# A change to a kernel

A Trainium2 kernel in Tile. Each change is traced through the code before it is run; then its result is given, and at the end why.

## The inputs

From the reference program:

~~~python
D_MODEL = 2048
BATCH = 1
SEQ = 256
DEPTH = 2
CHUNK = 64
EXPAND = 2
D_INNER = EXPAND * D_MODEL
HEAD_DIM = 128
N_HEADS = D_INNER // HEAD_DIM
N_LEFT_CHUNKS = 8
BAND = (N_LEFT_CHUNKS + 1) * CHUNK
REL_CLIP = 256
N_REL = 2 * REL_CLIP + 1
Q_BLOCK = 128
N_A_LAYERS = DEPTH // 2
N_B_LAYERS = DEPTH - N_A_LAYERS
EPS = 1e-6
NEG_INF = -1e30
N_META = 16
D_MIX = D_MODEL
CONV_W = D_MIX // 4
CONV_K = 31
HEAD_DIM_2 = 64
N_HEADS_2 = (D_MIX // 2) // HEAD_DIM_2
N_KV = 4
GROUP = N_HEADS_2 // N_KV
ATT_W = N_HEADS_2 * HEAD_DIM_2
KV_W = N_KV * HEAD_DIM_2
WINDOW = 128
BLOCK = 128
ROT_DIM = HEAD_DIM_2 // 4
ROPE_THETA = 500000.0
LRU_W = D_MIX // 4
LRU_HEADS = 8
LRU_HEAD_DIM = LRU_W // LRU_HEADS
LRU_CONV_K = 4
LRU_C = 8.0
IN_WIDTHS = (CONV_W, CONV_W, CONV_W,
             ATT_W, KV_W, KV_W, ATT_W,
             LRU_W, LRU_W)
IN_TOTAL = sum(IN_WIDTHS)
OUT_IN = CONV_W + ATT_W + LRU_W
LN_EPS = 1e-5
DEEPNORM_ALPHA = (2.0 * DEPTH) ** 0.25
NEG_INF_2 = -1e30
def setup_inputs(seed=0):
    out = dict(first_inputs(seed))
    for name, value in second_inputs(seed + 1).items():
        if name != "x":
            out[name + "_2"] = value
    return out
def setup_inputs(seed=0):
    import zlib
    import numpy as np
    out = dict(_drawn_inputs(seed))
    spreads = {}
    factors = {'a_norm': 8.0,
     'a_rel_bias': 8.0,
     'kv_norm': 8.0,
     'f_w': 2.912,
     'b_norm': 8.0,
     'final_norm': 2.888,
     'ln_in_g_2': 2.863,
     'conv_dw_b_2': 8.0,
     'conv_ln_g_2': 52.633,
     'conv_ln_b_2': 52.553,
     'conv_pw_b_2': 38.531,
     'attn_sinks_2': 48.367,
     'lru_conv_b_2': 8.0,
     'lru_ba_2': 200.0,
     'lru_bx_2': 64.0,
     'ln_in_b_2': 4.008}
    for name, (base, spread) in spreads.items():
        noise = np.random.default_rng([zlib.crc32(name.encode()), seed]).standard_normal(out[name].shape)
        drawn = base * np.exp(spread * noise) if base else spread * noise
        out[name] = __import__('jax').numpy.asarray(drawn.astype(out[name].dtype))
    for name, factor in factors.items():
        out[name] = (out[name] * factor).astype(out[name].dtype)
    return out
~~~

## The kernel

This version passes the check below. Parts that the changes do not touch are left out, as marked.

~~~python
import math
from contextlib import ExitStack
import numpy as np
import concourse.bass as bass
import concourse.tile as tile
from concourse import mybir
from concourse._compat import with_exitstack
F32 = mybir.dt.float32
F32R = mybir.dt.float32r
AF = mybir.ActivationFunctionType
ALU = mybir.AluOpType
AX = mybir.AxisListType
PSUM = bass.MemoryType.PSUM
DRAM = bass.MemoryType.DRAM
P = 128
S = 256
NM = 16
L = S + NM
LW = L + 2
HS = 8 * LW
NFIRST = 16
NI = 3
FIN = [(0, 2), (2, 4), (6, 2), (8, 4), (12, 2), (14, 2)]
TAB = 2 * L + 128 + 416 + 16
FILL = 2500.0
# ... lines 26 to 31 stand in the diff
NH = 32
SC_A = 128.0 ** -0.5
SC_2 = 64.0 ** -0.5
NEG = -1.0e30
LOOK = 3
RAWB = 4
ALPHA = 4.0 ** 0.25
# ... lines 39 to 51 left out
class Estimate:
    SETS = {"Exp": "e", "Ln": "e", "Silu": "s", "Sigmoid": "g", "Sqrt": "q", "Tanh": "e"}
    def __init__(self):
        self.clk = {"pe": 0.0, "dve": 0.0, "act": 0.0, "dma": 0.0, "pool": 0.0}
        self.use, self.base, self.ring, self.act_set, self.done = {}, {}, {}, None, 0.0
    @staticmethod
    def box(ap):
# ... lines 59 to 61 left out
        lo = hi = f0
        for st, n in l[1:]:
            d = st * (n - 1)
            lo, hi = lo + min(d, 0), hi + max(d, 0)
        return ap.tensor.name, p0, p0 + l[0][1], lo, hi + 1
    def alloc(self, tag, bufs, t):
# ... lines 68 to 70 left out
        r.append(t.tensor.name)
    def start(self, eng, ins, outs, cost, lag=60.0):
        s = self.clk[eng]
        for aps, wr in ((ins, False), (outs, True)):
            for ap in aps:
                n, p0, p1, f0, f1 = self.box(ap)
                old = self.base.get(n)
                if wr and old is not None:
                    s = max([s] + [u[4] + lag for u in self.use.get(old, [])])
                for q0, q1, g0, g1, e, w, en in self.use.get(n, []):
# ... lines 81 to 83 left out
        for aps, wr in ((ins, False), (outs, True)):
            for ap in aps:
                n, p0, p1, f0, f1 = self.box(ap)
                u = self.use.setdefault(n, [])
                u.append((p0, p1, f0, f1, e, wr, eng))
                if len(u) > 160:
                    del u[:80]
        self.clk[eng] = self.last = e
        if eng != "pe" or cost > 0:
            self.done = max(self.done, e)
    def cost(self, eng, op, out, ins, k):
# ... lines 95 to 104 left out
        if eng == "act":
            t = 0.0
            f = k.get("func")
            f = self.SETS.get(getattr(f, "name", str(f)).split(".")[-1])
# ... lines 109 to 122 left out
class Lane:
    def __init__(self, est, eng, obj):
        self.est, self.eng, self.obj = est, eng, obj
    def __getattr__(self, op):
        fn = getattr(self.obj, op)
        def call(*a, **k):
            isap = lambda x: hasattr(x, "free_size")
            outs = [k[n] for n in ("out", "accum_out") if isap(k.get(n))]
# ... lines 131 to 133 left out
            est, e = self.est, self.eng
            est.start(e, ins, outs, est.cost(e, op, outs[0], ins, k))
            return fn(*a, **k)
        return call
class Pool:
    def __init__(self, est, pool, bufs=1):
        self.est, self.pool, self.bufs = est, pool, bufs
    def tile(self, shape, dtype, tag=None, name=None, **k):
        t = self.pool.tile(shape, dtype, **({"tag": tag} if tag else {}), name=name, **k)
        self.est.alloc((id(self), tag or name), k.get("bufs", self.bufs), t)
        return t
class Chunk:
    def __init__(self, mm, begin=None, evac=None, spawn=(), need=(), after=()):
        self.mm, self.begin, self.evac = mm, begin, evac
        self.spawn, self.need, self.after = spawn, need, after
class Prog:
    def __init__(self, nc, est, lanes, wstream, raw, hl):
        self.nc, self.est, self.ws, self.raw, self.hl = nc, est, wstream, raw, hl
        self.V, self.SA = lanes
        self.chunks, self.tasks, self.pending = [], [], []
        self.rawt, self.ht, self.loaded = {}, {}, 0
        self.ready, self.said, self.forced, self.later = {}, {}, False, []
    def add(self, c):
        self.chunks.append(c)
    def load(self, i):
        ci, h = divmod(i, 2)
        if ci >= len(self.chunks):
# ... lines 161 to 164 left out
    def ahead(self, i):
        while self.loaded <= i:
            self.load(self.loaded)
            self.loaded += 1
    def high(self, i):
        if i < 2 * len(self.chunks):
# ... lines 171 to 173 left out
    def low(self, i):
        if i < 2 * len(self.chunks):
# ... lines 176 to 178 left out
    def defer(self, f):
        self.later.append(f)
    def spawn(self, g):
        self.tasks.append(g)
        self.ready[g] = self.est.done
        return g
    def advance(self, g):
        keep, self.est.done = self.est.done, 0.0
        said = next(g, "end")
        if self.est.done:
            self.ready[g] = self.est.done
        self.est.done = max(keep, self.est.done)
        self.said[g] = said
        if said == "end":
            self.tasks.remove(g)
        return said
    def step(self, force=False):
        clk = self.est.clk
        late = []
        for g in list(self.tasks):
# ... lines 199 to 205 stand in the diff
                if self.advance(g) != "fill" or force:
                    break
    def force(self):
        self.forced = True
        self.step(True)
        self.forced = False
    def drain(self, names):
        n, named = 0, lambda: [g for g in self.tasks if g.gi_code.co_name in names]
        while named():
            e0 = dict(self.est.clk)
            for g in named():
                while g in self.tasks and self.advance(g) == "fill":
                    pass
            if e0 == self.est.clk:
                self.force()
            n += 1
            assert n < 2000, names
    def run(self):
# ... lines 224 to 228 left out
        for i in range(2 * len(self.chunks)):
            ci, h = divmod(i, 2)
            c = self.chunks[ci]
            self.high(i + LOOK + 1)
            self.low(i + LOOK)
            if h == 0:
                if c.need:
                    self.flush()
                    self.drain(c.need)
                if c.begin:
                    c.begin()
# ... lines 240 to 242 left out
            if h == 1:
                if c.evac:
                    self.pending.append(lambda c=c: (self.drain(c.after), c.evac()))
                for g in c.spawn:
                    self.pending.append(lambda g=g: self.spawn(g()))
        self.flush()
        self.forced = True
        while self.tasks:
            self.step(True)
    def flush(self):
        todo, self.pending, self.later = self.pending + self.later, [], []
        self.est.done = 0.0
# ... lines 255 to 257 left out
def hybrid_kernel(ctx: ExitStack, tc: tile.TileContext, A: dict, stop=None, dump=None):
# ... lines 259 to 262 left out
    rawp = ctx.enter_context(tc.tile_pool(name="rawp", bufs=RAWB))
    hlp = ctx.enter_context(tc.tile_pool(name="hlp", bufs=LOOK + 2))
    com = ctx.enter_context(tc.tile_pool(name="com", bufs=1))
    scope = ctx.enter_context(ExitStack())
    wk = scope.enter_context(tc.tile_pool(name="wk", bufs=1))
    pacc = ctx.enter_context(tc.tile_pool(name="pacc", bufs=3, space=PSUM))
    ps2 = scope.enter_context(tc.tile_pool(name="ps2", bufs=2, space=PSUM))
    ps1 = scope.enter_context(tc.tile_pool(name="ps1", bufs=1, space=PSUM))
    dram = ctx.enter_context(tc.tile_pool(name="dram", bufs=1, space=DRAM))
    est = Estimate()
    V, SA, TE, GP = (Lane(est, e, o) for e, o in (("dve", nc.vector), ("act", nc.scalar), ("pe", nc.tensor), ("pool", nc.gpsimd)))
    const, slot, com, wk, ps1 = (Pool(est, p) for p in (const, slot, com, wk, ps1))
    hlp, pacc, ps2 = Pool(est, hlp, LOOK + 2), Pool(est, pacc, 3), Pool(est, ps2, 2)
    prog = Prog(nc, est, (V, SA), A["wstream"], rawp, hlp)
# ... lines 277 to 279 left out
    def tk(b, kt, c0=0, c1=S):
        return b[kt // 8][:, kt % 8, c0:c1]
    X = new("s0", "X", F32)
# ... lines 283 to 300 left out
    st = {}
    def mm3(acc, wt, j, mH, mL, first, last):
        H, Lo, w = wt[:, 0], wt[:, 1], slice(128 * j, 128 * j + 128)
        TE.matmul(acc, H[:, w], mH, start=first, stop=False)
        TE.matmul(acc, H[:, w], mL, start=False, stop=False)
        TE.matmul(acc, Lo[:, w], mH, start=False, stop=last)
    def mm2(acc, wt, j, both, mH, first, last):
        w = slice(128 * j, 128 * j + 128)
        two = [lambda: TE.matmul(acc[:, 0:512], wt[:, 0, w], both, start=first, stop=last),
               lambda: TE.matmul(acc[:, 256:512], wt[:, 1, w], mH, start=False, stop=False)]
        for f in two if first else two[::-1]:
            f()
    def fchunk(src, evac, n=None, kt0=0, first=True, last=True, key="acc", **kw):
        def begin():
            if first:
                st[key] = pacc.tile([P, 512], F32, tag="acc", name="acc")
        def mm(h, wt):
            for j in range(8):
                kt = kt0 + 8 * h + j
                f, l = first and h == 0 and j == 0, last and h == 1 and j == 7
                if n is None:
                    mm2(st[key], wt, j, *src(kt), f, l)
                else:
                    mm3(st[key][:, :n], wt, j, *src(kt), f, l)
                if j < 7 and j % MID == MID - 1:
                    prog.step()
        def ev():
            evac(st_acc.pop())
        st_acc = []
        def mm_(h, wt):
            mm(h, wt)
            if h == 1 and last:
                st_acc.append(st[key])
        prog.add(Chunk(mm_, begin, ev if last else None, **kw))
    def new4(tags, name):
        return [slot.tile([P, 4, 2, LW], F32R, tag=t + c, name=name + t + c) for t in tags for c in "ab"]
    def part(b, kt, i, n=1):
        t = b[kt // 4]
        return t[:, kt % 4, i, :S] if n == 1 else t[:, kt % 4:kt % 4 + n, i, :S]
    def moving(b):
        return lambda kt: (b[kt // 4][:, kt % 4, :, :S], part(b, kt, 0))
    def vchunk(half, b, evac, **kw):
        def begin():
            if half == 0:
                st["v0"] = pacc.tile([P, 512], F32, tag="acc", name="accv0")
                st["v1"] = pacc.tile([P, 512], F32, tag="acc", name="accv1")
        def mm(h, wt):
            for j in range(4):
                kt = 8 * half + 4 * h + j
                w = slice(256 * j, 256 * j + 256)
                f, l = kt == 0, kt == 15
                for t in range(2):
                    a, k = st[f"v{t}"], slice(128 * t, 128 * t + 128)
                    two = [lambda: TE.matmul(a, part(b, kt, 0)[:, k], wt[:, :, w], start=f, stop=l),
                           lambda: TE.matmul(a[:, 256:512], part(b, kt, 1)[:, k], wt[:, 0, w], start=False, stop=False)]
                    for x in two if f else two[::-1]:
                        x()
        prog.add(Chunk(mm, begin, (lambda: evac(st["v0"], st["v1"])) if half == 1 else None, **kw))
    ssum = com.tile([P, L], F32, tag="ssum", name="ssum")
    def sq_acc(x, first, c0=NM, to=None):
        to = ssum if to is None else to
# ... lines 362 to 374 left out
    rs_b = wk.tile([P, S], F32, tag="rs_b", name="rs_b")
    rs_c = wk.tile([P, 2], F32, tag="rs_c", name="rs_c")
    def rms_stats():
        ps = ps2.tile([P, 512], F32, tag="s", name="ps_st")
        TE.matmul(ps[:, :S], ones, ssum[:, NM:], start=True, stop=True)
        for t in range(2):
            TE.matmul(ps[:, S + t:S + t + 1], ssum[:, NM + 128 * t:NM + 128 * t + 128], ones[:, 0:1], start=True, stop=True)
        yield
        SA.activation(out=rs_b, in_=ps[:, :S], func=AF.Sqrt, scale=1.0 / DM, bias=eps[:, 0:1])
        SA.activation(out=rs_c, in_=ps[:, S:S + 2], func=AF.Sqrt, scale=1.0 / DM, bias=eps[:, 0:1])
        V.reciprocal(out=rs_b, in_=rs_b)
        V.reciprocal(out=rs_c, in_=rs_c)
    def gsplit(name, kt, x, h, lo):
        g = par(name, kt)
        SA.activation(out=h, in_=x, func=AF.Copy, scale=g)
        V.scalar_tensor_tensor(out=lo, in0=x, scalar=g, in1=h.bitcast(F32), op0=ALU.mult, op1=ALU.subtract)
    hA = new4(("s1", "s2"), "hA")
    def prepare(i):
        if i == 0:
            prog.ahead(0)
            for k0 in (4, 8, 12):
                x_load(k0)
                if k0 == 4:
                    prog.ahead(1)
            prog.ahead(2)
            late_consts()
        for kt in range(*((0, 4), (4, 8), (8, 16))[i]) if i < 3 else ():
            gsplit("a_norm", kt, tk(X, kt, NM, L), part(hA, kt, 0), part(hA, kt, 1))
    prog.prepare = prepare
    def first_stats():
        sq = new("s3", "xsq", F32)
        part = [ssum[:, NM:], com.tile([P, L], F32, tag="sq", name="ssum1", bufs=SQB)[:, NM:]]
        for c in range(2):
            SA.activation(out=sq[c][:, :, NM:L], in_=X[c][:, :, NM:L], func=AF.Square)
            yield
            V.tensor_reduce(out=part[c], in_=sq[c][:, :, NM:L].rearrange("p k t -> p t k"), axis=AX.X, op=ALU.add)
        V.tensor_tensor(out=part[0], in0=part[0], in1=part[1], op=ALU.add)
        yield
        yield from rms_stats()
    cur = {}
    def both(acc, t=None, p=P):
        if t is None:
            t = wk.tile([P, S], F32, tag="evb", name="evb")[:p]
        V.tensor_copy(out=t, in_=acc[:p, S:])
        V.tensor_tensor(out=t, in0=acc[:p, :S], in1=t, op=ALU.add)
        return t
    def evq(i, scale):
        def f(acc):
            if i == 0:
                cur["q"] = wk.tile([P, 2, S], F32, tag="q", name="q")
            V.scalar_tensor_tensor(out=cur["q"][:, i], in0=both(acc), scalar=scale, in1=rs_b, op0=ALU.mult, op1=ALU.mult)
        return f
    def evk(i, key):
        def f(acc):
            if i == 0:
                cur[key] = wk.tile([P, 2, S], F32, tag=key, name=key)
            V.tensor_tensor(out=cur[key][:, i], in0=both(acc), in1=rs_b, op=ALU.mult)
        return f
    def evv(*acc):
        v = cur["v"] = wk.tile([P, 2, S], F32, tag="v", name="v")
        for t in range(2):
            both(acc[t], v[:, t])
        def scale():
            for t in range(2):
                SA.activation(out=v[:, t], in_=v[:, t], func=AF.Copy, scale=rs_c[:, t:t + 1])
            lo = split("vs", v[:, 0])
            prog.defer(lambda vs=cur["vs"]: (lo(), cur.update(vnew=(v, vs, est.last))))
        prog.defer(scale)
    def scores(i):
        q, k = cur["q"], cur["k"]
        s = ps2.tile([P, 512], F32, tag="s", name="s")
        TE.matmul(s[:, 0:128], q[:, i, 0:128], k[:, i, 0:128], start=True, stop=True)
        qs, ks = cur["qs"], cur["ks"]
# ... lines 448 to 453 left out
    def split(key, x):
        t = cur[key] = wk.tile([P, 2] + list(x.shape[1:]), F32R, tag=key, name=key)
# ... lines 456 to 480 left out
    def pv_mm(i, pt, v):
        o = ps2.tile([P, 512], F32, tag="o", name="o")
        d = slice(128 * i, 128 * i + 128)
        (v, vs), ps = v, cur["pts"]
# ... lines 485 to 487 left out
    def att_core(add, op):
        lo = [split("qs", cur["q"][:, :, 128:256]), split("ks", cur["k"])]
        yield
        for f in lo:
# ... lines 492 to 494 left out
        yield
        e0 = softmax(s0, *add[0], op)
        yield
        s1 = scores(1)
        t0 = transposes(e0)
        yield
# ... lines 501 to 507 stand in the diff
        t1 = transposes(e1)
        yield
        pt = pt_evac(t1)
        yield
        cur["o"] = o + [pv_mm(1, pt, v)]
    def bias_load(g):
        b = wk.tile([P, 2, S], F32, tag="bias", name="bias", bufs=2)
        t = A["rel"]
        src = bass.AP(tensor=t.tensor, offset=t.offset + 2 * g * 513 + 129, ap=[[1, P], [513, 2], [1, S]])
# ... lines 517 to 520 left out
    def att_a(g):
        def att_task():
            b = cur.pop("bias")
            if g + 1 < 16:
                cur["bias"] = bias_load(g + 1)
            yield from att_core([(b[:, i, 127::-1], b[:, i, 255::-1]) for i in range(2)], ALU.add)
        return att_task
    def gate_a(g):
        def gate_task():
            gt = cur["g"]
            SA.activation(out=gt, in_=gt, func=AF.Silu)
            yield
            while "o" not in cur:
                yield
            o = cur.pop("o")
# ... lines 536 to 538 left out
            for i in range(2):
                kt = (2 * g + i) % 16
                V.tensor_tensor(out=gt[:, i], in0=o[i][:, :S], in1=gt[:, i], op=ALU.mult)
                H = part(og[g // 8], kt, 0)
                SA.copy(out=H, in_=gt[:, i])
                V.tensor_tensor(out=part(og[g // 8], kt, 1), in0=gt[:, i], in1=H.bitcast(F32), op=ALU.subtract)
        return gate_task
    combm = com.tile([P, NM], F32, tag="combm", name="combm")
# ... lines 547 to 553 stand in the diff
        yield
        ps = ps1.tile([P, 512], F32, tag="t", name="ps_m")
        TE.matmul(ps[:, 0:NM], ones, r[:, 0], start=True, stop=True)
        yield
        SA.activation(out=r[:, 0], in_=ps[:, 0:NM], func=AF.Copy, scale=1.0 / DM)
        V.tensor_tensor(out=mt, in0=mt, in1=r[:, 0:1].to_broadcast([P, KT, NM]), op=ALU.subtract)
        for c in range(2):
# ... lines 561 to 569 left out
        V.reciprocal(out=combm, in_=combm)
    cur["bias"] = bias_load(0)
    st["fs"] = prog.spawn(first_stats())
    for g in range(16):
        mv = moving(hA)
        fchunk(mv, evq(0, SC_A))
        fchunk(mv, evq(1, SC_A))
# ... lines 577 to 584 stand in the diff
        vchunk(1, hA, evv)
        fchunk(mv, evk(0, "g"))
        fchunk(mv, evk(1, "g"), spawn=[gate_a(g)])
    def ogsrc(kt):
        return moving(og[kt // 16])(kt % 16)
    hkv, hb = [], []
    def add_to(x, acc):
        for a in (acc[:, :S], acc[:, S:]):
            V.tensor_tensor(out=x, in0=a, in1=x, op=ALU.add)
    def ev_x1(m):
        def f(acc):
            x = tk(X, m, NM, L)
            add_to(x, acc)
            if m == 0:
                hkv.extend(new4(("s1", "s2"), "hkv"))
            gsplit("kv_norm", m, x, part(hkv, m, 0), part(hkv, m, 1))
            sq_acc(x, m == 0)
        return f
    for m in range(0, 16, 2):
        for i in range(2):
            fchunk(ogsrc, None, last=False, key=f"acc{i}")
        for i in range(2):
            fchunk(ogsrc, ev_x1(m + i), kt0=16, first=False, key=f"acc{i}", need=("gate_task", "att_task") if m + i == 0 else (),
                   spawn=[rms_stats] if m + i == 15 else [])
    if stop == "A":
        prog.run()
        for c in range(2):
            nc.sync.dma_start(out=dump[:, 8 * c:8 * c + 8], in_=X[c][:, :, NM:L])
        return
    def hb_task():
# ... lines 615 to 621 stand in the diff
    def ev_f(acc):
        z = wk.tile([32, S], F32, tag="f0", name="fz")
        V.tensor_tensor(out=z, in0=both(acc, p=32), in1=rs_b[0:32], op=ALU.mult)
        cur["z"] = z
    def f_task():
        z = cur.pop("z")
        V.tensor_scalar(out=z, in0=z, scalar1=fb, scalar2=None, op0=ALU.add)
        y = wk.tile([32, S], F32, tag="f1", name="fy")
        u = wk.tile([32, S], F32, tag="f2", name="fu")
        w = wk.tile([32, S], F32, tag="f3", name="fw")
# ... lines 632 to 646 left out
        cur["cb"] = cum_load(0)
# ... lines 648 to 654 left out
    def cum_load(g):
        t = wk.tile([P, 2, S], F32, tag="bias", name="cb", bufs=2)
        nc.sync.dma_start(out=t, in_=cumd[2 * g:2 * g + 2, :].partition_broadcast(P))
        return t
    cmask = wk.tile([P, S], F32, tag="cmask", name="cmask")
    def att_b(g):
        def att_task():
            cb = cur.pop("cb")
            if g + 1 < 16:
                cur["cb"] = cum_load(g + 1)
            d = []
            for i in range(2):
                x = wk.tile([P, 384], F32, tag="dec", name="dec", bufs=2)
                c0, c1 = cumq[:, 0, 2 * g + i:2 * g + i + 1], cumq[:, 1, 2 * g + i:2 * g + i + 1]
                V.scalar_tensor_tensor(out=x[:, 0:128], in0=cb[:, i, 0:128], scalar=c0, in1=cmask[:, 128:], op0=ALU.subtract, op1=ALU.add)
                V.scalar_tensor_tensor(out=x[:, 128:], in0=cb[:, i], scalar=c1, in1=cmask, op0=ALU.subtract, op1=ALU.add)
                d.append(x)
            yield from att_core([(x[:, 0:128], x[:, 128:]) for x in d], ALU.subtract)
        return att_task
    ogf = {}
    ogb = {}
    def gate_b(g):
        def gate_task():
            gt = cur["g"]
            SA.activation(out=gt, in_=gt, func=AF.Silu)
            yield
            while "o" not in cur:
                yield
            o = cur.pop("o")
            if g % 8 == 0:
                ogf[g // 8] = new(("s5", "s6")[g // 8], "ogf", F32)
            for i in range(2):
# ... lines 687 to 700 stand in the diff
    kvsrc, bsrc = moving(hkv), moving(hb)
    fchunk(kvsrc, ev_f, after=("rms_stats",), spawn=[f_task, cm_load, hb_task])
# ... lines 703 to 712 stand in the diff
        return moving(ogb[kt // 16])(kt % 16)
    banks = [0.0] * 5
    def get():
        while not (banks and (prog.forced or min(banks) <= est.clk["pe"])):
            yield
        return bank()
    def bank():
        t = banks.pop(banks.index(min(banks)))
        b = B2["ps"].tile([P, 512], F32, tag="g", name="bank")
        est.use[b.tensor.name] = [(0, P, 0, 512, t, True, "")]
        return b
    def take():
        while not banks:
            prog.force()
        return bank()
    def put(b):
        banks.append(est.last)
# ... lines 730 to 734 left out
    def open_block2():
        scope.close()
        B2["ps"] = ctx.enter_context(tc.tile_pool(name="psg", bufs=5, space=PSUM))
        w = Pool(est, ctx.enter_context(tc.tile_pool(name="wk2", bufs=1)))
# ... lines 739 to 751 left out
    def boundary(gname, bname, c0, first, move, slots=None, last=False):
        S_ = {"todo": [], "c": False, "late": []}
        n = L - c0
        def shift_task():
            b = yield from get()
# ... lines 757 to 761 left out
        def fin(m):
            x = tk(X, m, c0, L)
            if first:
# ... lines 765 to 767 left out
            if move:
                y, h, lo, g = tk(X, m, 0, L), tk(B2["hH"], m, 0, L), tk(B2["hL"], m, 0, L), par(gname, m)
                SA.activation(out=h, in_=y, func=AF.Copy, scale=g)
                S_["late"].append(lambda: V.scalar_tensor_tensor(out=lo, in0=y, scalar=g, in1=h.bitcast(F32), op0=ALU.mult, op1=ALU.subtract))
            if last and m == 15:
# ... lines 773 to 775 left out
            S_["late"].append(sq_acc2(x, m == 0, c0, ssum))
            if m == 0:
                SA.copy(out=sumd[:, c0:], in_=x)
            else:
                S_["late"].append(lambda: V.tensor_tensor(out=sumd[:, c0:], in0=sumd[:, c0:], in1=x, op=ALU.add))
# ... lines 781 to 787 left out
        def post(m):
            if not (last and m == 15):
                run_late()
            x = tk(X, m, c0, L)
            if m == 0 and move:
                B2["hH"], B2["hL"] = new(slots[0], "dH"), new(slots[1], "dL")
                for c in range(2):
                    for j, nm in ((L, gname), (L + 1, bname)):
                        p = par(nm, 8 * c, 8).unsqueeze(2)
                        h, lo = B2["hH"][c][:, :, j:j + 1], B2["hL"][c][:, :, j:j + 1]
                        SA.copy(out=h, in_=p)
                        V.tensor_tensor(out=lo, in0=p, in1=h.bitcast(F32), op=ALU.subtract)
            if first:
                S_["late"].append(sq_acc2(x, m == 0, c0, B2["sx2"]))
            if m < 4:
                t = shift[:, c0:]
                if first and m == 0:
                    V.tensor_scalar(out=t, in0=x, scalar1=par("final", m), scalar2=None, op0=ALU.mult)
                elif first:
# ... lines 807 to 811 left out
                if m == 3:
                    S_["g"] = prog.spawn(shift_task())
            S_["todo"].append(m)
            if m > 3:
                while not S_["c"]:
                    prog.advance(S_["g"])
                for _ in range(16 if m == 15 else 2 if m % 3 == 2 else 1):
# ... lines 819 to 822 left out
            else:
                prog.spawn(late_task())
        return post
    def ln_stats(c0, first):
        def ln_task():
            n = L - c0
            b1 = yield from get()
            TE.matmul(b1[:, :n], ones, ssum[:, c0:], start=True, stop=True)
            b2 = yield from get()
            TE.matmul(b2[:, :n], ones, sumd[:, c0:], start=True, stop=True)
            b3 = None
            if first:
                b3 = yield from get()
# ... lines 836 to 844 left out
            if first:
# ... lines 846 to 852 left out
            if first:
# ... lines 854 to 867 left out
    def ev_x2(m):
        post = post_in
        def f(acc):
            if m == 0:
                open_block2()
            x = tk(X, m, NM, L)
            add_to(x, acc)
            post(m)
        return f
# ... lines 877 to 885 stand in the diff
        return
    def hsrc(c0):
        return lambda kt: (tk(B2["hH"], kt, c0, LW), tk(B2["hL"], kt, c0, LW))
    def carve(ap, off, n, w=L):
        return ap[:, off:off + n * w].rearrange("p (t n) -> p t n", n=w)
    def layer(l):
        cq = 0 if l == 0 else NM
        nq = L - cq
        T = {}
        F = {}
        def flag(f):
            F[f] = est.done
        def wait(*fs):
            while not all(f in F and (prog.forced or F[f] <= est.clk["pe"]) for f in fs):
                yield
# ... lines 901 to 949 left out
        def norm_task():
            comb, nb = T["ab"]
            late = None
            for m in range(16):
                x, g, b = tk(X, m, 0, L), par(gin, m), par(bin_, m)
                h, lo = tk(T["hH"], m, 0, L), tk(T["hL"], m, 0, L)
# ... lines 956 to 961 left out
                late = lambda x=x, h=h, lo=lo: V.tensor_tensor(out=lo, in0=x, in1=h.bitcast(F32), op=ALU.subtract)
# ... lines 963 to 965 left out
        def glu(i):
            def then():
                cv, sg = T["cv"], T["sg"]
                def f():
                    V.tensor_tensor(out=T["cpad"][:, i, 30:], in0=cv, in1=sg, op=ALU.mult)
                    flag(("c", i))
                prog.defer(f)
# ... lines 973 to 979 left out
        def conv_task():
            for i in (0, 2):
                yield from wait(("c", i), ("c", i + 1))
                for k in range(N_CONV):
                    for j in (i, i + 1):
                        o, x = T["cacc"][:, j, :nq], T["cpad"][:, j, k + cq:k + L]
# ... lines 986 to 995 left out
            b = yield from get()
# ... lines 997 to 1006 left out
            b = yield from get()
# ... lines 1008 to 1019 left out
            h, lo = T["caH"], T["caL"] = ca[:, 0:4], ca[:, 4:8]
# ... lines 1021 to 1026 left out
        def pw_mm(h, wt):
            acc = []
            for mo in range(2):
# ... lines 1030 to 1032 left out
                acc.append((2 * h + mo, a))
            def e():
                for i, a in acc:
                    y = T["cg"][:, i, cq:]
                    V.scalar_tensor_tensor(out=y, in0=a[:, :nq], scalar=par(f"pwb{l}", i), in1=y, op0=ALU.add, op1=ALU.mult)
                    put(a)
            prog.pending.append(e)
        def rot(x, c0, name):
            def rot_task():
                b = yield from get()
                TE.matmul(b[:, :L - c0], B2["R"], x[:, c0:], start=True, stop=True)
                yield
                t = B2["wk"].tile([P, L], F32, tag="rt", name="rt", bufs=2)[:, c0:]
                V.tensor_tensor(out=t, in0=b[:, :L - c0], in1=B2["Sn"][:, c0:], op=ALU.mult)
                put(b)
                V.tensor_tensor(out=x[:, c0:], in0=x[:, c0:], in1=B2["C"][:, c0:], op=ALU.mult)
                V.tensor_tensor(out=x[:, c0:], in0=x[:, c0:], in1=t, op=ALU.add)
                flag(name)
            return rot_task
        def v_task():
            for j in range(2):
# ... lines 1054 to 1057 left out
                b = yield from get()
# ... lines 1059 to 1070 left out
            flag("v")
        def att(p):
            def att2_task():
                yield from wait(*[("q", 4 * p + h) for h in range(4)], ("k", p), "v", *(["sc0"] if p else []))
# ... lines 1075 to 1080 left out
                for u in range(9):
                    if u < 8:
                        h, b = divmod(u, 2)
                        bk = yield from get()
# ... lines 1085 to 1087 left out
                        done.append((bk, b, h))
# ... lines 1089 to 1123 left out
                bk = yield from get()
# ... lines 1125 to 1131 left out
                for j in range(2):
                    o = []
                    for b in range(2):
                        x = yield from get()
                        o.append(x)
                    for y in range(j + 1):
                        bks = []
                        for b in range(2):
                            bk = yield from get()
# ... lines 1141 to 1143 left out
                            bks.append(bk)
                        if y == 1:
                            flag(f"sc{p}")
# ... lines 1147 to 1154 left out
                            g = 2 * p + b
                            TE.matmul(o[b][64 * b:64 * b + 64, 128 * h:128 * h + 128], B2["vm"][:, h, 64 * g:64 * g + 64],
                                      pmt[:, 256 * b + 128 * j:256 * b + 128 * j + 128], start=False, stop=h == 3)
                    yield
                    for b in range(2):
                        r = slice(64 * b, 64 * b + 64)
# ... lines 1161 to 1171 stand in the diff
            yield
            bks = []
            for b in range(2):
                bk = yield from get()
                r = slice(64 * b, 64 * b + 64)
                TE.matmul(bk[0:64, 0:NM], qm[r, :], k[r, p, 0:NM], start=True, stop=True)
                bks.append(bk)
# ... lines 1179 to 1197 left out
            bk = yield from get()
# ... lines 1199 to 1205 left out
            for b in range(2):
                x = yield from get()
                o.append(x)
            for b in range(2):
                g = 2 * p + b
                TE.matmul(o[b][64 * b:64 * b + 64, 0:64], B2["vm"][:, 0, 64 * g:64 * g + 64], B2["ptm"][:, b], start=True, stop=True)
            yield
            for b in range(2):
# ... lines 1214 to 1219 stand in the diff
            V.tensor_scalar(out=z[:, 0], in0=lam, scalar1=-1.0, scalar2=None, op0=ALU.mult)
            V.tensor_tensor(out=z[:, 1], in0=z[:, 0], in1=lam, op=ALU.max)
            SA.activation(out=z[:, 1], in_=z[:, 1], func=AF.Exp, scale=-1.0)
            yield
            log1p(z[:, 2], z[:, 1], z[:, 3])
            V.scalar_tensor_tensor(out=z[:, 0], in0=z[:, 0], scalar=0.0, in1=z[:, 2], op0=ALU.max, op1=ALU.add)
# ... lines 1226 to 1228 left out
        def lru_task():
            xr, r, iv, tmp = T["xr"], T["r"], T["i"], T["tmp"]
            for i in range(4):
                yield from wait(("rx", i))
# ... lines 1233 to 1242 left out
            for j, (dst, bn) in enumerate(((r, "ba"), (iv, "bx"))):
                for i in range(4):
                    b = yield from get()
# ... lines 1246 to 1271 left out
            yield from wait("rg")
            V.tensor_tensor(out=T["rg"][:, :, cq:], in0=xr[:, :, cq:], in1=T["rg"][:, :, cq:], op=ALU.mult)
            flag("lru")
        def silu_rg():
            SA.activation(out=T["rg"][:, :, cq:], in_=T["rg"][:, :, cq:], func=AF.Silu)
            flag("rg")
        def hsplit(src, dst, kt0, n=4):
            h, lo = (T[d][:, kt0:kt0 + n, :nq] if len(src.shape) == 3 else T[d][:, kt0, :nq] for d in dst)
            SA.copy(out=h, in_=src)
            yield
            V.tensor_tensor(out=lo, in0=src, in1=h.bitcast(F32), op=ALU.subtract)
        def ag_dst(t):
            while t > 3 and ("mix", t - 4) not in F:
                prog.force()
# ... lines 1286 to 1292 stand in the diff
            yield from hsplit(a, dst, kt)
        def mix_tiles(pair):
            for k, tag in pair:
                T[k] = slot.tile([P, 8, LW], F32R, tag=tag, name="mix" + k)
        def mix_lo():
            yield from wait("lru")
            mix_tiles((("H0", sd[0] + "a"), ("L0", sd[0] + "b")))
            yield from hsplit(T["rg"][:, :, cq:], ("H0", "L0"), 0)
            yield
            for t in range(4):
                yield from mix_att(t, ("H0", "L0"), 4 + t)
                yield
        def mix_hi():
            yield from wait("sc1")
            mix_tiles((("H1", sd[1] + "a"), ("L1", sd[1] + "b")))
            for t in range(4):
                yield from mix_att(4 + t, ("H1", "L1"), t)
                yield
            yield from wait("pw")
            for i in range(2):
                yield from hsplit(T["cg"][:, 2 * i:2 * i + 2, cq:], ("H1", "L1"), 4 + 2 * i, 2)
        def hs(kt):
            return tk(T["hH"], kt, 0, L), tk(T["hL"], kt, 0, L)
        def hq(kt):
            return tk(T["hH"], kt, cq, L), tk(T["hL"], kt, cq, L)
        mark = lambda f: (lambda: flag(f))
        first_chunk = len(prog.chunks)
        def pchunk(c0, dst, func=AF.Identity, then=None, **kw):
            k = len(prog.chunks) - first_chunk
            if k < NFIRST:
                fchunk(hsrc(c0), ev(c0, dst, func, then), n=LW - c0, **kw)
            else:
                kw["need"] = ("norm_task",) if k == NFIRST else ()
                fchunk(hs if c0 == 0 else hq, ev1(c0, dst, func, then), n=L - c0, **kw)
                if k == NFIRST:
                    c = prog.chunks[-1]
                    bg = c.begin
                    c.begin = lambda: (bg(), begin_scratch())
        for i in range(4):
            pchunk(0, cv_dst, after=("ln_task",) if i == 0 else (), spawn=[norm_task, lru_prep_task, conv_task] if i == 0 else [])
            pchunk(0, sg_dst, AF.Sigmoid, glu(i))
        b0 = prog.chunks[first_chunk]
        ev0 = b0.evac
        b0.evac = lambda: (begin_layer(), ev0())
        for j in range(2):
            pchunk(0, lambda j=j: T["k"][:, j], spawn=[lambda j=j: rot(T["k"][:, j], 0, ("k", j))()])
        for j in range(2):
# ... lines 1340 to 1346 stand in the diff
            pchunk(cq, lambda i=i: T["rg"][:, i, cq:], then=silu_rg if i == 3 else None)
        for i in range(4):
            pchunk(cq, lambda i=i: T["cg"][:, i, cq:], then=silu_cg if i == 3 else None)
        for t in range(8):
            pchunk(cq, lambda t=t: ag_dst(t), AF.Silu, then=mark(("ag", t)), spawn=[mix_lo, mix_hi] if t == 0 else [])
        post = boundary(f"pg{l}", f"pb{l}", cq, False, l == 0, ("s2", "s3"), l == 1)
        def ev_o(m):
            def f(acc):
                x = tk(X, m, cq, L)
# ... lines 1356 to 1358 left out
        def msrc(kt):
            return T["H%d" % (kt // 8)][:, kt % 8, :nq], T["L%d" % (kt // 8)][:, kt % 8, :nq]
# ... lines 1361 to 1365 left out
                    two[m] = pacc.tile([P, 512], F32, tag="acc", name="acct") if m < 3 else take()
# ... lines 1367 to 1377 left out
        for i in range(NI):
            if i == NI - 1:
                prog.add(Chunk(pw_mm, need=("conv_task",), evac=lambda: flag("pw")))
            prog.add(Chunk(two_mm(2 * i, 0), need=("mix_lo",) if i == 0 else ()))
        for i in range(NI):
            prog.add(Chunk(two_mm(2 * i, 1), need=("mix_hi",) if i == 0 else (), evac=two_ev(2 * i)))
        for m in range(2 * NI, 16):
            fchunk(msrc, ev_o(m), n=nq, spawn=[ln_stats(cq, False)] if m == 15 and l == 0 else [])
    layer(0)
    layer(1)
    prog.run()
    b1, b2 = bank(), bank()
    for b, u, w in ((b2, sumd[:, NM:], tk(X, 15, NM, L)), (b1, ssum[:, NM:], B2["sq15"][:, NM:])):
        TE.matmul(b[:, :S], ones, u, start=True, stop=False)
        TE.matmul(b[:, :S], ones, w, start=False, stop=True)
    mean, c = (com.tile([P, L], F32, tag=t, name=t)[:, NM:] for t in ("nb", "comb"))
    SA.activation(out=mean, in_=b2[:, :S], func=AF.Copy, scale=1.0 / DM)
    SA.activation(out=c, in_=b2[:, :S], func=AF.Square, scale=1.0 / DM)
# ... lines 1396 to 1399 left out
    V.scalar_tensor_tensor(out=c, in0=b1[:, :S], scalar=1.0 / DM, in1=c, op0=ALU.mult, op1=ALU.subtract)
# ... lines 1401 to 1442 left out
def pack(w, k0, c0, nk=16, nc_=128):
    b = w[k0:k0 + 128 * nk, c0:c0 + nc_].reshape(nk, 128, nc_).transpose(1, 0, 2)
    return b.reshape(128, nk * nc_)
def layout(inp):
    f = {k: np.asarray(v) for k, v in inp.items()}
    ch = []
    a = f["a_w_in"][0]
    for g in range(16):
        for part in (0, 1):
            for i in (0, 1):
                ch.append(pack(a, 0, part * DI + 256 * g + 128 * i))
        for i in (0, 1):
            ch.append(pack(a, 1024 * i, 2 * DI + 256 * g, 8, 256))
        for i in (0, 1):
            ch.append(pack(a, 0, 3 * DI + 256 * g + 128 * i))
    a = f["a_w_out"][0]
    for m in range(0, 16, 2):
        for i in (0, 1):
            for j in (0, 1):
                ch.append(pack(a, 2048 * i, 128 * (m + j)))
    ch.append(pack(np.concatenate([f["f_w"], np.zeros((DM, 96), np.float32)], axis=1), 0, 0))
    kv, bw = f["kv_w"], f["b_w_in"][0]
# ... lines 1465 to 1475 stand in the diff
            for j in (0, 1):
                ch.append(pack(a, 2048 * i, 128 * (m + j)))
    perm = np.concatenate([64 * (8 * (t // 4) + 4 * b + t % 4) + np.arange(64) for t in range(8) for b in (0, 1)])
    lwt = np.zeros((2, 128, 8, 128), np.float32)
    for l in range(2):
        w = f["w_in_2"][l]
# ... lines 1482 to 1490 left out
        for o in order:
            ch.append(pack(w[:, o], 0, 0))
        wo = f["w_out_2"][l][np.concatenate([np.arange(1536, 2048), 512 + perm, np.arange(512)])]
        for h in range(2):
            for i in range(NI):
                if h == 0 and i == NI - 1:
                    p = f["conv_pw_w_2"][l].reshape(4, 128, 4, 128).transpose(1, 2, 0, 3)
                    ch.append(p.reshape(128, 2048))
                ch.append(np.concatenate([pack(wo, 1024 * h, 128 * m, 8) for m in (2 * i, 2 * i + 1)], axis=1))
        for m in range(2 * NI, 16):
            ch.append(pack(wo, 0, 128 * m))
# ... lines 1502 to 1527 left out
    return {
        "meta": np.ascontiguousarray(f["meta_tokens_2"].T.reshape(16, 128, NM).transpose(1, 0, 2)),
        "lruw": lwt,
        "wstream": np.stack(ch),
# ... lines 1532 to 1537 left out
def kernel(**inputs):
    import concourse.bacc as bacc
    from concourse.bass_utils import run_bass_kernel_spmd
    nc = bacc.Bacc("TRN2", target_bir_lowering=False, num_devices=1, **BACC)
    arrays = {f"in_{k}": np.ascontiguousarray(v) for k, v in layout(inputs).items()}
    A = {k[3:]: nc.dram_tensor(k, v.shape, mybir.dt.from_np(v.dtype), kind="ExternalInput").ap() for k, v in arrays.items()}
    A["out"] = nc.dram_tensor("out", (P, KT, S), F32, kind="ExternalOutput").ap()
# ... lines 1545 to 1548 left out
    return np.ascontiguousarray(o.transpose(2, 1, 0)).reshape(1, S, DM)
~~~

## The check

Each version is built for the chip and then run in the instruction-level simulator with its race detector on. The run must end, and the outputs must be finite and agree with the reference within bounds. A version can fail by a data race, a semaphore race, a deadlock, NaN or inf, wrong values, a read of memory that it has not written, or a refusal by the build. The simulator fills memory that was never written with NaN and refuses most reads of bytes that still belong to an earlier tile. Tile gives a tile its slot at its first write; tiles of one tag take their slots in the order in which the code first writes them, while other ready work may be reordered; a deadlock over slots is found when the kernel is built.

## Change 1, to the kernel above

~~~diff
--- before.py
+++ after.py
@@ -26,6 +26,7 @@
 MID = 4
 SQB = 2
 BACK = 4000.0
+MARG = 400.0
 KT = 16
 DM = 2048
 DI = 4096
@@ -199,7 +200,7 @@
             if self.said.get(g) == "fill":
                 late.append(g)
                 continue
-            if force or (self.ready.get(g, 0.0) <= clk["pe"] and max(clk["dve"], clk["act"]) < clk["pe"] + BACK):
+            if force or (self.ready.get(g, 0.0) + MARG <= clk["pe"] and max(clk["dve"], clk["act"]) < clk["pe"] + BACK):
                 self.advance(g)
         for g in late:
             while clk["dve"] < clk["pe"] + FILL or force:
@@ -501,7 +502,7 @@
         pt = pt_evac(t0)
         e1 = softmax(s1, *add[1], op)
         yield
-        while "vnew" not in cur or not (prog.forced or cur["vnew"][2] <= est.clk["pe"]):
+        while "vnew" not in cur or not (prog.forced or cur["vnew"][2] + MARG <= est.clk["pe"]):
             yield
         v = cur.pop("vnew")[:2]
         o = [pv_mm(0, pt, v)]
@@ -547,7 +548,7 @@
     def meta_task():
         mt = wk.tile([P, KT, NM], F32, tag="dec", name="mt", bufs=2)
         nc.sync.dma_start(out=mt, in_=A["meta"])
-        for _ in range(4):
+        for _ in range(10):
             yield
         r = wk.tile([P, 2, NM], F32, tag="mr", name="mr")
         V.tensor_reduce(out=r[:, 0], in_=mt.rearrange("p k t -> p t k"), axis=AX.X, op=ALU.add)
@@ -577,8 +578,8 @@
         fchunk(mv, evk(0, "k"))
         if g == 0:
             first = [c.evac for c in prog.chunks]
-            for c in prog.chunks[:2]:
-                c.evac, c.begin = None, lambda: st.update(acc=ps2.tile([P, 512], F32, tag="o", name="acc0"))
+            for c, t in zip(prog.chunks, "oos"):
+                c.evac, c.begin = None, lambda t=t: st.update(acc=ps2.tile([P, 512], F32, tag=t, name="acc0"))
             prog.chunks[2].evac, prog.chunks[2].after = (lambda: [e() for e in first]), ("first_stats",)
         fchunk(mv, evk(1, "k"), spawn=[att_a(g)] + ([meta_task] if g == 1 else []))
         vchunk(0, hA, evv)
@@ -615,7 +616,7 @@
         hb.extend(new4(("s3", "s4"), "hb"))
         for kt in range(KT):
             gsplit("b_norm", kt, tk(X, kt, NM, L), part(hb, kt, 0), part(hb, kt, 1))
-            if kt % 2:
+            if kt % 4 == 3:
                 yield
     cumd = dram.tile([NH, S], F32, name="cumd")
     cumq = wk.tile([P, 2, NH], F32, tag="cumq", name="cumq")
@@ -687,14 +688,18 @@
                 V.tensor_tensor(out=tk(ogf[g // 8], (2 * g + i) % 16), in0=o[i][:, :S], in1=gt[:, i], op=ALU.mult)
         return gate_task
     def og_split(b):
-        def og_task():
+        def split_all():
             ogb[b] = new4((("s1", "s2"), ("s3", "s4"))[b], f"ogb{b}")
-            for kt in range(0, KT, 2):
-                x, h, lo = ogf[b][kt // 8][:, kt % 8:kt % 8 + 2, :S], part(ogb[b], kt, 0, 2), part(ogb[b], kt, 1, 2)
+            for kt in range(0, KT, 4):
+                x, h, lo = ogf[b][kt // 8][:, kt % 8:kt % 8 + 4, :S], part(ogb[b], kt, 0, 4), part(ogb[b], kt, 1, 4)
                 SA.copy(out=h, in_=x)
+                yield
                 V.tensor_tensor(out=lo, in0=x, in1=h.bitcast(F32), op=ALU.subtract)
-                yield
-        return og_task
+        def og0_task():
+            yield from split_all()
+        def og1_task():
+            yield from split_all()
+        return (og0_task, og1_task)[b]
     def cm_load():
         nc.sync.dma_start(out=cmask, in_=A["cmask"])
         yield
@@ -703,10 +708,13 @@
     for g in range(16):
         fchunk(kvsrc, evk(0, "k"))
         fchunk(kvsrc, evk(1, "k"))
-        vchunk(0, hkv, evv)
-        vchunk(1, hkv, evv, spawn=[og_split(0)] if g == 15 else [])
-        fchunk(bsrc, evq(0, SC_A), need=("f_task", "hb_task", "cm_load") if g == 0 else ())
-        fchunk(bsrc, evq(1, SC_A), spawn=[att_b(g)])
+        for x in "vq" if g == 0 else "qv":
+            if x == "v":
+                vchunk(0, hkv, evv)
+                vchunk(1, hkv, evv, spawn=[og_split(0)] if g == 15 else [])
+            else:
+                fchunk(bsrc, evq(0, SC_A), need=("f_task", "hb_task", "cm_load") if g == 0 else ())
+                fchunk(bsrc, evq(1, SC_A), spawn=[att_b(g)])
         fchunk(bsrc, evk(0, "g"))
         fchunk(bsrc, evk(1, "g"), spawn=[gate_b(g)] + ([og_split(1)] if g == 15 else []))
     def ogbsrc(kt):
@@ -877,9 +885,9 @@
     post_in = boundary("lng", "lnb", NM, True, True, ("s5", "s6"))
     for m in range(0, 16, 2):
         for i in range(2):
-            fchunk(ogbsrc, None, last=False, key=f"acc{i}")
+            fchunk(ogbsrc, None, last=False, key=f"acc{i}", need=("og0_task",) if m + i == 0 else ())
         for i in range(2):
-            fchunk(ogbsrc, ev_x2(m + i), kt0=16, first=False, key=f"acc{i}", need=("att_task", "gate_task", "og_task") if m + i == 0 else (),
+            fchunk(ogbsrc, ev_x2(m + i), kt0=16, first=False, key=f"acc{i}", need=("att_task", "gate_task", "og1_task") if m + i == 0 else (),
                    spawn=[ln_stats(NM, True)] if m + i == 15 else [])
     if stop == "B":
         prog.run()
@@ -1161,11 +1169,10 @@
                         SA.copy(out=q[r, 4 * p:4 * p + 4, NM + 128 * j:NM + 128 * j + 128],
                                 in_=o[b][r, :].rearrange("p (h n) -> p h n", h=4))
                         put(o[b])
-                if cq == 0:
-                    yield from meta_queries(p)
-                flag(f"attm{p}")
+                flag(f"att{p}")
             return att2_task
         def meta_queries(p):
+            yield from wait(*[("q", 4 * p + h) for h in range(4)], ("k", p), "v", *(["attm0"] if p else []))
             q, k, w = T["q"], T["k"], B2["wk"]
             qm = w.tile([P, 64], F32, tag="qm", name="qm")
             SA.copy(out=qm.rearrange("p (h n) -> p h n", h=4), in_=q[:, 4 * p:4 * p + 4, 0:NM])
@@ -1214,6 +1221,7 @@
                 r = slice(64 * b, 64 * b + 64)
                 SA.copy(out=q[r, 4 * p:4 * p + 4, 0:NM], in_=o[b][r, 0:64].rearrange("p (h n) -> p h n", h=4))
                 put(o[b])
+            flag(f"attm{p}")
         def lru_prep_task():
             z = B2["wk"].tile([P, 5, 4], F32, tag="cl", name="cl")
             lam = par(f"lam{l}", 0, 4)
@@ -1286,7 +1294,7 @@
             T["ag", t] = B2["wk"].tile([P, L], F32, tag="agt", name="agt", bufs=4)
             return T["ag", t][:, cq:]
         def mix_att(t, dst, kt):
-            yield from wait(f"attm{t // 4}", ("ag", t))
+            yield from wait(f"att{t // 4}", ("ag", t), *([f"attm{t // 4}"] if cq == 0 else []))
             a = T["q"][:, t, cq:]
             V.tensor_tensor(out=a, in0=a, in1=T["ag", t][:, cq:], op=ALU.mult)
             flag(("mix", t))
@@ -1340,7 +1348,7 @@
             pchunk(0, lambda j=j: T["vf"][:, j], spawn=[v_task] if j == 1 else [])
         for t in range(8):
             pchunk(cq, lambda t=t: T["q"][:, t, cq:],
-                   spawn=[lambda t=t: rot(T["q"][:, t], cq, ("q", t))()] + ([att(t // 4)] if t % 4 == 3 else []))
+                   spawn=[lambda t=t: rot(T["q"][:, t], cq, ("q", t))()] + ([att(t // 4)] + ([lambda t=t: meta_queries(t // 4)] if cq == 0 else []) if t % 4 == 3 else []))
         for i in range(4):
             pchunk(0, lambda i=i: T["rpad"][:, i, 3:], then=mark(("rx", i)), spawn=[lru_task] if i == 0 else [])
         for i in range(4):
@@ -1465,11 +1473,9 @@
     for g in range(16):
         for i in (0, 1):
             ch.append(pack(kv, 0, 256 * g + 128 * i))
-        for i in (0, 1):
-            ch.append(pack(kv, 1024 * i, DI + 256 * g, 8, 256))
-        for part in (0, 1):
-            for i in (0, 1):
-                ch.append(pack(bw, 0, part * DI + 256 * g + 128 * i))
+        v = [pack(kv, 1024 * i, DI + 256 * g, 8, 256) for i in (0, 1)]
+        q, z = ([pack(bw, 0, part * DI + 256 * g + 128 * i) for i in (0, 1)] for part in (0, 1))
+        ch += (v + q if g == 0 else q + v) + z
     a = f["b_w_out"][0]
     for m in range(0, 16, 2):
         for i in (0, 1):
~~~

### Trace

1. Hunks in order.
- `MARG = 400.0`: a build-time number. It is added to `ready` in `step` and to `cur["vnew"][2]` in `att_core`.
- `meta_task`: ten yields before its reduce instead of four. Touches wk tags "dec" and "mr" and PSUM tag "t".
- First chunks: chunks 0, 1, 2 now accumulate in ps2 tags "o", "o", "s". Chunk 2 used pacc before.
- `hb_task`: yields every four tiles instead of two.
- `og_split`: blocks of four tiles, a yield between the copy and the subtract, generators named `og0_task` and `og1_task`.
- Block B: q before v for g >= 1, with `layout` reordered to match.
- `need`: `og0_task` before the first out chunk, `og1_task` at the second pair.
- `meta_queries`: now its own task, with flags `att{p}` and `attm{p}` split.

2. MARG. Can a task starve? `step` has `force or (...)`, and the vnew loop has `prog.forced or`. `drain` calls `force()` when the clocks stand still, and the tail of `run` sets `forced = True`. Tasks only start later. MARG is a number at build time and adds no semaphore; Tile derives its waits from the issued program.

3. First chunks. At that point `prog.chunks` holds q0, q1, k0. `first` is taken before the loop, so all three evacs are kept. `zip(prog.chunks, "oos")` gives o, o, s, and `t=t` binds each one. Each `mm_` appends its own `st["acc"]` at h == 1, so k1's later `pacc.tile` does not lose chunk 2's bank.
Banks: pacc 3 + ps2 2x2 + ps1 1 = 8, as before. Could tag "s" jam? Its users before chunk 2's evac are chunk 2's accumulator and `ps_st` in `rms_stats`: two tiles in two slots. The evac runs after `drain(("first_stats",))`, which needs `ps_st` and not a third "s". `scores(0)` of att(0) is the third; att(0) is spawned behind k1's evac, later in `pending` than chunk 2's. Tag "o": two slots, read by that same evac; the next "o" is in `pv_mm`. The shape [P,512] fp32 is one bank. Closed.

4. `meta_task`. Spawned at g == 1 with about fourteen groups of steps remaining, so ten yields are used up long before block B. Its "t" bank may meet `transposes`; the reader of either tile needs its own matmul, and tiles of one tag take their slots in the order of their first writes, so slots likely pass on in order. The mt tile is 256 floats in a "dec" slot of 384. Closed.

5. `hb_task`. kt = 3, 7, 11, 15 yield, and all 16 tiles are split. `need=("f_task", "hb_task", "cm_load") if g == 0` stands before the first hb read, as q(0) still follows v(0). Closed.

6. Stream order. Code for g = 0: k k v v q q g g; layout: k k, `v + q`, z. For g = 1 and g = 15: k k q q v v g g; layout: `q + v`, z. The v packs have 1024-row halves, and `vchunk(0)` reads kt 0..7. The counts agree.

7. `att_b` with q first. att(g) is now spawned before v(g). Could it take an old `vnew`? `cur.pop("vnew")` in att(g-1) removes the old one. For g = 1: vnew(0) was set before q(0), att(0) is spawned behind q1(0), and six chunks (g g k k q q) pass before att(1) exists. For g = 8, att(7) gets vnew after v(7) and has g g k k q q to finish.
Could `cur["k"]` or `cur["q"]` be replaced before `scores(1)`? The next k evac comes five chunks after the spawn for g >= 1 (v v g g k) and three for g = 0 (g g k), and `scores(1)` does not wait for v. Block A has the same sequence q k, att, v, g. Closed.

8. hkv against ogb0. `new4(("s1", "s2"), ...)` reuses hkv's slots. og_split(0) is spawned from `vchunk(1, hkv, ...)` at g = 15, the last hkv reader in the new order too. ogb1 takes s3 and s4 behind the last hb chunk. Closed.

9. og_split indices. kt = 0, 4, 8, 12: `kt % 8:kt % 8 + 4` is 0:4 or 4:8, and `part(ogb, kt, 0, 4)` is `t[:, 0:4, 0, :S]` of `b[kt // 4]`. Operands are [P,4,256] in SBUF, legal on ACT and DVE. The generator object's code name is og0_task or og1_task, since `yield from` leaves the outer code as `gi_code`; `drain` finds it.

10. Does og1 read ogf[1] tiles 14 and 15 before gate_b(15) issues their writes? Only program order protects this read. The copy of kt 12..15 is og1's fourth advance; before, it was the eighth. gate_b(15) waits on `"o" not in cur`, and att(15) needs vnew(15), now later than before.
evv is pended after vchunk1; `scale` and then `lo` are deferred, so three flushes pass before vnew. The per-half calls in run (lines 240 to 242) are left out. Two chunks g0, g1 lie between vnew's source and og1's spawn, and the new `need=("og0_task",)` calls `flush()` before the out chunk.
From vnew, att takes: pv, transposes, pt_evac, second pv. Spawn order is att, gate, og1, and both `step` and `drain` go in list order. If vnew arrives no later than og1's first advance, att's fourth advance sets o, gate issues in the same pass, and og1's fourth advance follows. With flushes each half, vnew comes in g1 and att is further ahead. Estimated readiness could still upset a tie, so this is narrow but not shown to break.

11. og0. Its source ogf[0] was complete at g = 7. The new need drains it before kt 0 is read; the second pair drains att, gate and og1 before kt 16.

12. `meta_queries`. Spawned for t = 3 and 7 only if cq == 0. It reads and writes q columns 0:NM; att2 writes `NM + 128 * j` onward: disjoint. Its wait covers q, k and v; p = 1 also waits attm0, which p = 0 now flags at its end, so `B2["ptm"]` is not shared in time.
`mix_att` reads `q[:, t, cq:]`: layer 0 waits att and attm; layer 1 waits att only, and att is always flagged. No printed line still waits on attm in layer 1.

13. Banks, five in all. att2 holds o (2) plus bks (2); meta_queries holds at most two by the printed lines. If only these two hold banks, a standstill needs att at 3 and meta at 1, a total of 4, so one bank is free and either one finishes. `rot` and `lru_task` take one at a time. The puts inside 1179 to 1197 are left out, as are the softmax scratch names.

14. Weighing. No printed line yields a certain fault. Riskiest is og1's read of ogf[1] tiles 14 and 15, closed by list order with gate_b(15) spawned ahead in `spawn=[gate_b(g)] + ([og_split(1)] ...)` and att's head start; a slip there would be a read of unwritten data. Next is scratch shared by meta_queries and att2 in unseen lines. The forecast is a pass.

Verdict before the run: it passes the check (chance of passing: 71 in 100).

### Result

The version passed the check.

## Why change 1 passed

A near version read memory that it had not written, or went out of bounds:

~~~text
RuntimeError: Attempt to read data for sbuf tensor ogb0s2a_16296 (id: 1965) accessed memory that's potentially conflicting with
  - hkvs2a_7647 (line 143, id: 929)
~~~

From that version to this one:

~~~diff
--- before.py
+++ after.py
@@ -689,12 +689,16 @@
         return gate_task
     def og_split(b):
-        def og_task():
+        def split_all():
             ogb[b] = new4((("s1", "s2"), ("s3", "s4"))[b], f"ogb{b}")
-            for kt in range(0, KT, 2):
-                x, h, lo = ogf[b][kt // 8][:, kt % 8:kt % 8 + 2, :S], part(ogb[b], kt, 0, 2), part(ogb[b], kt, 1, 2)
+            for kt in range(0, KT, 4):
+                x, h, lo = ogf[b][kt // 8][:, kt % 8:kt % 8 + 4, :S], part(ogb[b], kt, 0, 4), part(ogb[b], kt, 1, 4)
                 SA.copy(out=h, in_=x)
+                yield
                 V.tensor_tensor(out=lo, in0=x, in1=h.bitcast(F32), op=ALU.subtract)
-                yield
-        return og_task
+        def og0_task():
+            yield from split_all()
+        def og1_task():
+            yield from split_all()
+        return (og0_task, og1_task)[b]
     def cm_load():
         nc.sync.dma_start(out=cmask, in_=A["cmask"])
@@ -882,7 +886,7 @@
     for m in range(0, 16, 2):
         for i in range(2):
-            fchunk(ogbsrc, None, last=False, key=f"acc{i}")
+            fchunk(ogbsrc, None, last=False, key=f"acc{i}", need=("og0_task",) if m + i == 0 else ())
         for i in range(2):
-            fchunk(ogbsrc, ev_x2(m + i), kt0=16, first=False, key=f"acc{i}", need=("att_task", "gate_task", "og_task") if m + i == 0 else (),
+            fchunk(ogbsrc, ev_x2(m + i), kt0=16, first=False, key=f"acc{i}", need=("att_task", "gate_task", "og1_task") if m + i == 0 else (),
                    spawn=[ln_stats(NM, True)] if m + i == 15 else [])
     if stop == "B":
~~~

The easiest place to break was the hand-over of slot tags s1 and s2 from `hkv` to `ogb[0]`. The line that keeps it right is `need=("og0_task",) if m + i == 0 else ()` on the first out chunk, whose matmuls read `ogb[0]` through `ogbsrc` for kt 0 to 15. In `run`, a chunk with `need` calls `self.flush()` and then `self.drain(c.need)` before its matmuls, so every `SA.copy(out=h, in_=x)` and subtract of the split is issued first.

The near version had no `need` on that chunk; `og_task` was drained only before the second pair (`kt0=16`). With q before v, `og_split(0)` is spawned behind the last v chunk and only chunks g0 and g1 remain before the first out chunk, where v before q left q0 and q1 as well, so nothing made the split's eight trips finish before that chunk was issued. Its message fits: a read of `ogb0s2a` met bytes still belonging to `hkvs2a`. Tile gives a slot at the first write, and on a slot that an earlier tile has used, a tile read before its write finds the earlier tile's bytes. s2a holds kt 8 to 11, the later part of the split.

The two names let the first chunk wait for `og0_task` without draining `og1_task`, which is spawned later.

On a chip. No chip run of this version is shown, and a pass in the simulator leaves that open.

The trace in hindsight. The forecast was right. Step 11 decided it: "The new need drains it before kt 0 is read". Step 8 closed the s1/s2 reuse only from the side of hkv's last reader; the near message concerns the other side, the read of ogb0 before its write.

Loose in step 10: "before, it was the eighth". Tiles 14 and 15, which the step asks about, were then copied in the eighth of eight trips, but tiles 12 and 13 in the seventh. False in step 10: "att's fourth advance sets o". No yield stands between `o = [pv_mm(0, pt, v)]` and `t1 = transposes(e1)`, so counted from the advance that finds vnew it is the third, which only widens att's lead. Step 7's "vnew(0) was set before q(0)" disagrees with step 10's three flushes: the first of them is the one that the `need` of q(0) calls, so by that count vnew(0) comes after q(0) has begun; the step's conclusion does not depend on it, since att(0) waits for vnew. Step 14 ranked og1's read of ogf[1] riskiest; the near run shows og0's late split was the live risk. Step 10's order argument remained "narrow", and rested partly on the left-out calls in `run`; steps 13 and 14 left scratch names unseen. The pass settles these doubts for this schedule in the simulator only.

To carry over. When chunks are reordered so that a task is spawned nearer to the first reader of its output, check that this first reader itself has a `need` on that task, since a drain at a later chunk comes too late.
